# A change to a kernel

A Trainium2 kernel in Tile for eight cores. Each change is traced through the code before it is run; then its result is given, and at the end why.

## The inputs

From the reference program:

~~~python
D_MODEL = 1024
BATCH = 1
SEQ = 256
DEPTH = 2
GRID_W = 64
CTX_LEN = 256
M_HEADS = 4
M_HEAD_DIM = 128
M_WIDTH = M_HEADS * M_HEAD_DIM
M_CHUNK = 128
M_CONV = 5
MLA_HEADS = 8
MLA_Q_RANK = 256
MLA_KV_RANK = 128
MLA_NOPE = 64
MLA_ROPE = 32
MLA_V = 64
MLA_QK = MLA_NOPE + MLA_ROPE
G_HEADS = 8
G_KV_HEADS = 2
G_HEAD_DIM = 64
N_BRANCH = 3
BRANCH_W = 512
D_FF = 2816
Q_BLOCK = 128
ROPE_THETA = 10000.0
EPS = 1e-6
IN_SPLITS = (M_WIDTH, M_WIDTH, M_WIDTH, M_WIDTH, 4 * M_HEADS,
             MLA_Q_RANK, MLA_KV_RANK, MLA_ROPE,
             G_HEADS * G_HEAD_DIM, G_KV_HEADS * G_HEAD_DIM, G_KV_HEADS * G_HEAD_DIM,
             N_BRANCH * D_MODEL)
D_IN = sum(IN_SPLITS)
kernel_name = 'hybrid_mlstm_mla_gqa_prefix_block'
_drawn_inputs = setup_float32
def setup_float32(seed: int = 0) -> dict:
    key = jax.random.key(0)
    ks = jax.random.split(key, 24)
    f32 = jnp.float32
    D = D_MODEL
    def nrm(k, shape, scale):
        return jax.random.normal(k, shape, f32) * scale
    def gain(k, shape):
        return 1.0 + 0.02 * jax.random.normal(k, shape, f32)
    gk = jax.random.split(ks[8], 4)
    b_mgate = jnp.stack([
        nrm(gk[0], (DEPTH, M_HEADS), 0.1),
        jax.random.uniform(gk[1], (DEPTH, M_HEADS), f32, 3.0, 6.0),
        nrm(gk[2], (DEPTH, M_HEADS), 0.1),
        jax.random.uniform(gk[3], (DEPTH, M_HEADS), f32, 3.0, 6.0),
    ], axis=1)
    return {
        'x': nrm(ks[0], (BATCH, SEQ, D), 1.0),
        'c': nrm(ks[1], (BATCH, D), 1.0),
        'ctx': nrm(ks[2], (BATCH, CTX_LEN, D), 1.0),
        'c_ctx': nrm(ks[3], (D,), 1.0),
        'w_mod': nrm(ks[4], (DEPTH, D, 9 * D), 0.5 * D ** -0.5),
        'b_mod': nrm(ks[5], (DEPTH, 9 * D), 0.01),
        'g_norm': gain(ks[6], (DEPTH, 3, D)),
        'w_ffn_in': nrm(ks[7], (DEPTH, 2, D, 2 * D_FF), D ** -0.5),
        'w_ffn_out': nrm(ks[9], (DEPTH, 2, D_FF, D), D_FF ** -0.5),
        'w_in': nrm(ks[10], (DEPTH, D, D_IN), D ** -0.5),
        'b_mgate': b_mgate,
        'w_conv': nrm(ks[11], (DEPTH, M_CONV, 1, 2 * M_WIDTH), M_CONV ** -0.5),
        'g_mhead': gain(ks[12], (DEPTH, M_WIDTH)),
        'g_cq': gain(ks[13], (DEPTH, MLA_Q_RANK)),
        'g_ckv': gain(ks[14], (DEPTH, MLA_KV_RANK)),
        'w_uq': nrm(ks[15], (DEPTH, MLA_Q_RANK, MLA_HEADS * MLA_QK), MLA_Q_RANK ** -0.5),
        'w_ukv': nrm(ks[16], (DEPTH, MLA_KV_RANK, MLA_HEADS * (MLA_NOPE + MLA_V)), MLA_KV_RANK ** -0.5),
        'g_q_mla': gain(ks[17], (DEPTH, MLA_QK)),
        'g_k_mla': gain(ks[18], (DEPTH, MLA_QK)),
        'g_q_gqa': gain(ks[19], (DEPTH, G_HEAD_DIM)),
        'g_k_gqa': gain(ks[20], (DEPTH, G_HEAD_DIM)),
        'w_branch': nrm(ks[21], (DEPTH, N_BRANCH, BRANCH_W, D), BRANCH_W ** -0.5),
        'w_out': nrm(ks[22], (DEPTH, D, D), D ** -0.5),
    }
def setup_float32(seed=0):
    import zlib
    import numpy as np
    out = dict(_drawn_inputs(seed))
    spreads = {}
    factors = {'b_mod': 5.123,
     'g_norm': 8.0,
     'g_mhead': 44.571,
     'g_cq': 8.0,
     'g_ckv': 8.0,
     'g_q_mla': 8.0,
     'g_k_mla': 8.0,
     'g_q_gqa': 8.0,
     'g_k_gqa': 8.0}
    for name, (base, spread) in spreads.items():
        noise = np.random.default_rng([zlib.crc32(name.encode()), seed]).standard_normal(out[name].shape)
        drawn = base * np.exp(spread * noise) if base else spread * noise
        out[name] = __import__('jax').numpy.asarray(drawn.astype(out[name].dtype))
    for name, factor in factors.items():
        out[name] = (out[name] * factor).astype(out[name].dtype)
    return out
def setup_inputs():
    return {k: jnp.asarray(v).astype(jnp.bfloat16) for k, v in setup_float32(0).items()}
~~~

## The kernel

This version passes the check below. Parts that the changes do not touch are left out, as marked.

~~~python
import numpy as np
import concourse.bass as bass
from concourse import mybir
AF = mybir.ActivationFunctionType
ALU = mybir.AluOpType
AX = mybir.AxisListType
BF = mybir.dt.bfloat16
H = mybir.dt.float16
F32 = mybir.dt.float32
I32 = mybir.dt.int32
GRP = [list(range(8))]
EPS = 1e-6
# ... lines 13 to 23 left out
def _tables():
# ... lines 25 to 29 left out
    def cs(inv):
        ang = np.concatenate([rows * inv, cols * inv], axis=-1)
        c, s = np.cos(ang), np.sin(ang)
        C = np.concatenate([c, c], -1)
        S = np.concatenate([-s, s], -1)
        return [a.reshape(2, 128, -1).transpose(1, 0, 2).reshape(128, -1) for a in (C, S)]
    i = np.arange(128)
    ident = np.eye(128)
    up = (i[:, None] <= i[None, :]).astype(np.float32)
    lo = (i[:, None] >= i[None, :]).astype(np.float32)
    gC, gS = cs(inv_g)
    mC, mS = cs(inv_m)
    const = np.concatenate([ident, up, lo, gC, gS, mC, mS], axis=1).astype(np.float32)
    mask = np.zeros((2, 128, 2, 2, 128), np.float32)
# ... lines 44 to 46 left out
            q = 128 * p + i[None, :]
            mask[p, :, 0, j, :] = s <= q
            mask[p, :, 1, j, :] = s >= q
# ... lines 50 to 56 stand in the diff
        cst = es.enter_context(tc.sbuf_pool(name="cst", bufs=1))
        wm = es.enter_context(tc.sbuf_pool(name="wm", bufs=1))
        wf = es.enter_context(tc.sbuf_pool(name="wf", bufs=2))
        wi = es.enter_context(tc.sbuf_pool(name="wi", bufs=1))
# ... lines 61 to 70 left out
        class tmp:
            @staticmethod
            def tile(shape, dt, name):
                n = int(np.prod(shape[1:])) * mybir.dt.size(dt)
                for lim, pool, tag in pools:
                    if n <= lim:
                        return pool.tile(shape, dt, name=name, tag=tag or name)
                raise ValueError(name)
        psA = es.enter_context(tc.psum_pool(name="psA", bufs=6))
        psS = es.enter_context(tc.psum_pool(name="psS", bufs=2))
        def PA(shape, dt=F32):
            return psA.tile(shape, dt, name="pa", tag="pa")
        def PB(shape, dt=F32):
            return psA.tile(shape, dt, name="pa", tag="pa")
        def PS(shape, dt=F32):
            return psS.tile(shape, dt, name="pss", tag="pss")
        last = {}
        def TT(out, a, b, op):
            last["V"] = V.tensor_tensor(out, a, b, op)
        def STT(out, a, s, b, op0, op1):
            last["V"] = V.scalar_tensor_tensor(out, a, s, b, op0, op1)
        def TS(out, a, s1, s2, op0, op1=None):
            if op1 is None:
# ... lines 94 to 109 stand in the diff
                (s,) = cc.sems
                inc = cc.remote_dma_broadcast_einops(dst, src, remote_sem=s, **kw)
                cc.wait_inc(s, inc, acquire=[dst])
        def allgather(dst, src, stream):
            bcast(dst, src, stream, repeat="R p f -> S p R f")
        def gather_tok(dst, src, stream):
            bcast(dst[:].rearrange("p k (r t) -> p k r t", r=8), src[:], stream, repeat="R p k t -> S p k R t")
        def alltoall(dst, src, stream):
            bcast(dst, src, stream, rearrange="R p S f -> S p R f")
        def rsqrt(v, shape, nm):
            y = tmp.tile(shape, F32, name="rq_y" + nm)
            G.tensor_tensor(y[:], v, nhalf[0 : shape[0], 0 : shape[1]], ALU.pow)
# ... lines 122 to 125 left out
        def load(out, in_, depth=None):
# ... lines 127 to 129 left out
            if depth:
                fly = 0
                for e, m in reversed(bulk):
                    fly += m
                    if fly > depth:
                        tc.add_manual_dep(i.ins, e, mybir.DependencyInfo(DC.Sync, DR.DATA), reason="paced load")
# ... lines 136 to 152 left out
        SP.dma_start(out=cv[:, 0, :], in_=ins["c_ctx"][:].rearrange("(p k) -> p k", k=8))
        A.dma_start(out=cv[:, 1, :], in_=ins["c"][0, :].rearrange("(p k) -> p k", k=8))
# ... lines 155 to 161 left out
        A.dma_start(out=tab[:, 0:128], in_=tab_d[:, 0:128])
        A.dma_start(out=xt[0][:], in_=ins["ctx"][0])
        SP.dma_start(out=xt[1][:], in_=ins["x"][0])
        prow = cst.tile([48, 128], BF, name="prow")
        SP.dma_start(out=prow[:], in_=ins["g_norm"][:].rearrange("l n (t c) -> (l n t) c", c=128))
        brow = cst.tile([72, 2, 128], BF, name="brow")
        SP.dma_start(out=brow[:], in_=ins["b_mod"][:].rearrange("l (t c) -> t l c", c=128))
# ... lines 169 to 186 left out
        gC = tab[:, 384:512].rearrange("p (t d) -> p t d", t=2)
        gS = tab[:, 512:640].rearrange("p (t d) -> p t d", t=2)
        mC = tab[:, 640:704].rearrange("p (t d) -> p t d", t=2)
        mS = tab[:, 704:768].rearrange("p (t d) -> p t d", t=2)
        idb = cst.tile([128, 128], BF, name="idb")
        V.tensor_copy(idb[:], ident)
        idh = cst.tile([128, 128], H, name="idh")
# ... lines 194 to 233 left out
        mods = {}
# ... lines 235 to 243 left out
        def finish_mods(l, j0, j1, view):
            n = j1 - j0
            full = cst.tile([128, n, 8, 2], F32, name="mf%d_%d" % (l, j0))
            TT(
                full[:].rearrange("p j t s -> p (j t) s"),
                view,
                bT[:, l, 8 * j0 : 8 * j1].unsqueeze(2).to_broadcast([128, n * 8, 2]),
                ALU.add,
            )
            for j in range(j0, j1):
                v = full[:, j - j0]
                if j % 3 == 1:
                    o = cst.tile([128, 8, 2], F32, name="mA%d_%d" % (l, j))
                    gn = par[:, (l * 3 + j // 3) * 8 : (l * 3 + j // 3) * 8 + 8].unsqueeze(2).to_broadcast([128, 8, 2])
                    STT(o[:], v, 1.0, gn, ALU.add, ALU.mult)
                    mods[l, j] = o[:]
                elif j % 3 == 2:
                    o = cst.tile([128, 8, 2], F32, name="mG%d_%d" % (l, j))
                    TS(o[:], v, 0.5 if j == 5 else 8.0, None, ALU.mult)
                    mods[l, j] = o[:]
                else:
                    mods[l, j] = v
        d01 = mod_mm(lambda k, i: wm01[:, k, 128 * i : 128 * i + 128], 2, "a")
        finish_mods(0, 0, 2, d01[:].rearrange("p r (i s) -> p (r i) s", s=2))
        def small_params():
            load(tab[:, 128:NT], tab_d[:, 128:NT])
            prow2 = cst.tile([26, 128], BF, name="prow2")
# ... lines 271 to 277 left out
            gm_q = cst.tile([128, 2, 2, 96], BF, name="gmq")
            gg_q = cst.tile([128, 2, 2, 64], BF, name="ggq")
# ... lines 280 to 284 left out
            bgr = cst.tile([128, 2, 4, 4], BF, name="bgr")
            load(bgr[:], ins["b_mgate"][:].unsqueeze(0).to_broadcast([128, 2, 4, 4]))
            maskf = tmp.tile([128, 512], F32, name="maskf")
            load(maskf[:], mask_d[bass.ds(pid % 2, 1), :, :].rearrange("o p f -> p (o f)"))
            return prow2, gm_q, gg_q, gmh, bgr, maskf
        def small_compute(prow2, bgr, maskf):
            bg = cst.tile([128, 2, 4], F32, name="bg")
            V.tensor_copy(bg[:].rearrange("p l (g o) -> p (l g) o", o=1), bgr[:].rearrange("p l g h -> p (l g) h")[:, :, bass.ds(h_v, 1)])
            maskb = cst.tile([128, 2, 2, 128], H, name="maskb")
            V.tensor_copy(maskb[:].rearrange("p a b c -> p (a b c)"), maskf[:])
            pt2 = PS([128, 26], BF)
            PE.transpose(pt2[:], prow2[:], idb[0:26, 0:26])
            par2 = cst.tile([128, 26], F32, name="par2")
            V.tensor_copy(par2[:], pt2[:])
            return bg, maskb, par2
        def load_mixer(l):
            W = {}
            wqk = wi.tile([128, 8, 2, 128], BF, name="wqk")
# ... lines 303 to 335 left out
        def prep_mixer(l, W):
            V.tensor_copy(
                W["wt"][:, :, 192:196].unsqueeze(3),
                W["wg16"][:].rearrange("p k (g h) -> p k g h", g=4)[:, :, :, bass.ds(h_v, 1)],
            )
            for qk in range(2):
                for j in range(5):
                    c = 6 + 10 * qk + 5 * l + j
                    TS(W["dg"][:, qk, j, :], idb[:], par2[:, c : c + 1], None, ALU.mult)
        SN = ("c", "l")
        def tok_rsqrt(ps, n, nm):
            v = tmp.tile([32, n], F32, name="nv" + nm)
            TS(v[:], ps, EPS, None, ALU.add)
            r = rsqrt(v[:], [32, n], nm)
            return r
        def tok_bcast(r, n):
            pb = PS([128, n, 32])
            for i in range(n):
                mm(pb[:, i, :], r[:, i : i + 1].to_broadcast([32, 128]), ident[0:32, 0:32], True, True)
            return pb
        def norm_gen(s, Aj, Bj, out, key):
            xs = x[s]
            sq = tmp.tile([128, 8, 32], BF, name="sq")
# ... lines 359 to 370 stand in the diff
            h = act.tile([128, 8, 32], H, name="h" + SN[s])
            TT(h[:], t[:], Bj[:, :, s : s + 1].to_broadcast([128, 8, 32]), ALU.add)
# ... lines 373 to 383 stand in the diff
            t = tmp.tile([128, 8, 32], F32, name="ru")
            TT(t[:], ps[:], mods[gate][:, :, s : s + 1].to_broadcast([128, 8, 32]), ALU.mult)
            TT(x[s][:], x[s][:], t[:], ALU.add)
            if nxt:
                yield from norm_gen(s, mods[nxt[0], nxt[1] + 1], mods[nxt[0], nxt[1]], out, key)
        def out_proj(s, lhs, n_k, rhs, out, key, act_evac):
            src = act.tile([128, 8, 8, 32], H, name="osrc")
            for d2 in range(4):
# ... lines 392 to 395 left out
                o = src[:, :, 2 * d2 : 2 * d2 + 2, :].rearrange("p r e t -> p e r t")
                i = ps[:].rearrange("p e (r t) -> p e r t", r=8)
                if d2 in act_evac:
                    A.copy(o, i)
                else:
                    V.tensor_copy(o, i)
# ... lines 402 to 408 stand in the diff
            u = act.tile([128, 3, 256], H, name="u")
            for m in range(3):
                M = 128 if m < 2 else 96
                ps = PA([128, 2, 256])
                for ab in range(2):
                    for k in range(8):
                        mm(
                            ps[0:M, ab, :],
                            w1[:, k, ab, 128 * m : 128 * m + M],
                            hall[:, k, :],
                            k == 0,
# ... lines 420 to 432 stand in the diff
            yield from out_proj(s, lhs, 3, lambda k: u[0 : (128 if k < 2 else 96), k, :], out, key, (0, 1, 3))
        def latents_gen(l, s, hs, W, lat):
            h = hs[s][0]
            ps = PS([128, 4, 32])
            for m in range(4):
                M = 128 if m < 3 else 32
                for k in range(8):
                    mm(ps[0:M, m, :], W["wl"][:, k, 128 * m : 128 * m + M], h[:, k, :], k == 0, k == 7)
            sq = tmp.tile([128, 3, 32], BF, name="lsq")
            A.activation(sq[:, 0:2], ps[:, 0:2, :], AF.Square, scale=1.0 / 16)
            A.activation(sq[:, 2], ps[:, 2, :], AF.Square, scale=128 ** -0.5)
            lr = tmp.tile([128, 3, 32], F32, name="lr")
            A.copy(lr[:], ps[:, 0:3, :])
# ... lines 446 to 458 stand in the diff
                STT(lt[:, m, :], lr[:, m, :], par2[:, c : c + 1], r[:, 0 if m < 2 else 1, :], ALU.mult, ALU.mult)
# ... lines 460 to 466 stand in the diff
            V.memset(zp[:, :, 0:2], 0.0)
            V.memset(zp[:, :, 258:260], 0.0)
            ps = PA([128, 2, 256])
            qks = (1, 0) if queries else (1,)
            lo = 0 if queries else 1
            for qk in qks:
# ... lines 473 to 485 stand in the diff
            if queries:
                qT = act1.tile([128, 128], H, name="qT" + SN[s])
# ... lines 488 to 494 stand in the diff
            gt = act1.tile([128, 2, 4], F32, name="gt" + SN[s])
            V.memset(v1[:, :, 128:129], CQ)
            xn = act.tile([128, 2, 2, 64], F32, name="gxn")
            sq = tmp.tile([128, 2, 2, 64], F32, name="gsq")
            pts = []
            R[s].update(v1=v1, gv=gv, gt=gt)
            for t in range(2):
                pt_ = PA([128, 324])
                for k in range(8):
                    mm(pt_[:], hs[s][1][:, k, 128 * t : 128 * t + 128], W["wt"][:, k, :], k == 0, k == 7)
                A.activation(sq[:, t], pt_[:, 196:324].rearrange("p (a d) -> p a d", a=2), AF.Square, scale=0.125)
                TT(gt[:, t, :], pt_[:, 192:196], bg[:, l, :], ALU.add)
                A.activation(v1[:, t, 0:128], pt_[:, 0:128], AF.Copy, scale=CQ)
# ... lines 508 to 524 stand in the diff
                for a in range(2):
                    STT(dst[:, t, a, :], pts[t][:, d * a : d * a + d], r[:, 2 * t + a : 2 * t + a + 1], gain[:, a, :], ALU.mult, ALU.mult)
            n = d - o
            if s == 1:
                hf = n // 2
# ... lines 530 to 539 stand in the diff
            return xb
        def qk_T(s, xb, d, nm, queries):
            ps = PB([128, 2, 256], H)
            lo = 0 if queries else 1
            for a in range(lo, 2):
                for t in range(2):
                    tr(ps[0:d, a, 128 * t : 128 * t + 128], xb[:, t, a, :], idh[:])
            qkT = act1.tile([128, 2, 256], H, name=nm + "qkT" + SN[s])
            A.copy(qkT[0:d, lo:2], ps[0:d, lo:2])
            return qkT[0:d, 0, :], qkT[0:d, 1, :]
        def mla_gen(l, s, lat, W, queries, R):
            lall = lat[s]
            xn = act.tile([128, 2, 2, 96], F32, name="mxn")
            sq = tmp.tile([128, 2, 2, 96], F32, name="msq")
            mv = act1.tile([128, 2, 64], H, name="mv" + SN[s])
            pts = []
            for t in range(2):
                ps = PB([128, 256])
                def L(c, n=128):
                    return lall[0:n, c, 128 * t : 128 * t + 128]
                mm(ps[:, 0:96], L(0), W["wuq"][:, 0, :], True, False)
                mm(ps[:, 0:96], L(1), W["wuq"][:, 1, :], False, True)
                mm(ps[:, 96:160], L(2), W["wukv"][:, 0:64], True, True)
                mm(ps[:, 160:192], L(3, 32), idh[0:32, 0:32], True, True)
                mm(ps[:, 192:256], L(2), W["wukv"][:, 64:128], True, True)
# ... lines 565 to 575 stand in the diff
            scale = 64 ** -0.5 if hd == "g" else 96 ** -0.5
            nk = 256 * len(st)
            nj = nk // 128
            pT = act.tile([128, 4, 256], H, name="pT")
            pes = []
            for t in range(2):
                ps = PB([128, 512])
                for i, ks in enumerate(st):
                    mm(ps[:, 256 * i : 256 * i + 256], q[:, 128 * t : 128 * t + 128], R[ks][hd + "k"], True, True)
                mx = tmp.tile([128, 1], F32, name="amx")
                V.reduce_max(mx[:], ps[:, 0:nk], AX.X)
                nm = tmp.tile([128, 1], F32, name="anm")
                TS(nm[:], mx[:], -scale, None, ALU.mult)
# ... lines 589 to 607 stand in the diff
                mm(po[lo : lo + 64, :], R[st[j // 2]][hd + "v"][:, j % 2, :], pT[:, j, :], j == 0, j == nj - 1)
# ... lines 609 to 615 stand in the diff
            f = tmp.tile([128, 2, 2], F32, name="mg_f")
            fv = gt[:].rearrange("p t (d g) -> p g d t", g=2)
            ab = tmp.tile([128, 2, 2], F32, name="mg_ab")
            A.activation(ab[:], fv[:, 1], AF.Abs)
            ex = tmp.tile([128, 2, 2], F32, name="mg_ex")
# ... lines 621 to 626 stand in the diff
                V.memset(pre[:], 0.0)
            else:
                V.tensor_copy(pre[:], prev["ftot"][:].unsqueeze(2).to_broadcast([128, 2, 2]))
            TT(pre[:, 0, 1:2], pre[:, 0, 1:2], f[:, 0, 0:1], ALU.add)
# ... lines 631 to 637 stand in the diff
                mm(pb[:, d, :], onesf[:], pre[:, d, :], False, True)
            bb = act1.tile([128, 2, 2], F32, name="bb" + SN[s])
# ... lines 640 to 652 stand in the diff
            i1 = 0.0 if prev is None else prev["M"][:, 1, 0:1]
# ... lines 654 to 660 stand in the diff
            g = gs[s]
            nk = 2 * len(st)
            qT = R[s]["qT"]
            pm = PS([128, 2])
            mo = tmp.tile([1, 2, 128], F32, name="ml_mo")
            V.tensor_copy(mo[:], g["M"][0:1, :, own])
# ... lines 667 to 669 left out
            TT(mc[:].unsqueeze(2), pm[:].unsqueeze(2), g["b"][:, :, bass.ds(p_v, 1)], ALU.add)
            mn = tmp.tile([128, 2], F32, name="ml_mn")
            TS(mn[:], mc[:], -1.0, 80.0, ALU.mult, ALU.min)
            em = tmp.tile([128, 2], F32, name="ml_em")
            A.activation(em[:], mn[:], AF.Exp)
            pS = PB([128, 4, 128])
# ... lines 676 to 682 stand in the diff
                    for t in range(2):
                        e, w = (G, own_g) if d == 1 and t == 1 else (V, own)
                        e.tensor_scalar(
                            D[:, 2 * i + t, :], g["M"][:, d, w], gs[ks]["c"][:, d, t : t + 1], 0.0, ALU.subtract, ALU.max
# ... lines 687 to 692 stand in the diff
                ATs.append(AT)
            yield S()
            po = PS([128, 128])
            for k in range(8):
# ... lines 697 to 707 stand in the diff
                pn = PS([128, 129])
                for j in range(nk):
                    mm(pn[:], AT[:, j, :], R[st[j // 2]]["v1"][:, j % 2, :], j == 0, j == nk - 1)
                dn = tmp.tile([128, 1], F32, name="ml_dn")
                TS(dn[:], pn[:, 128:129], -1.0, em[:, d : d + 1], ALU.mult, ALU.max)
                TT(dn[:], dn[:], pn[:, 128:129], ALU.max)
                rc = tmp.tile([128, 1], F32, name="ml_rc")
                V.reciprocal(rc[:], dn[:])
# ... lines 716 to 722 stand in the diff
            hh = hd[1]
# ... lines 724 to 740 stand in the diff
                for k in range(8):
                    mm(pg_[:], W["wgt"][:, k, n, :], hs[s][1][:, k, :], k == 0, k == 7)
# ... lines 743 to 749 stand in the diff
                pp = PA([128, 256])
                if n == 0:
                    for hh in range(4):
                        mm(pp[:].rearrange("p (r t) -> p r t", r=2), W["wbm"][:, hh, :], ys[s][1][:, 2 * hh : 2 * hh + 2, :], hh == 0, hh == 3)
                else:
                    lo = 0 if n == 1 else 64
                    for r in range(8):
                        mm(pp[:], W["wbag"][lo : lo + 64, r, :], ys[s][2][lo : lo + 64, r, :], r == 0, r == 7)
                pr = tmp.tile([128, 256], F32, name="mpr%d" % n)
                STT(pr[:], gth[s, n][:], 1.0, pp[:], ALU.add, ALU.mult)
                if acc is None:
                    acc = pr
                else:
# ... lines 763 to 826 stand in the diff
        HS = [{} for _ in range(6)]
        SRC = [{} for _ in range(6)]
        R = [{0: {}, 1: {}} for _ in range(2)]
        LAT, GS, GTH, YS = ([{}, {}] for _ in range(4))
        W, P = {}, {}
        def add_mixer(l, st):
            E = lambda *k: ["%s%d%d" % (n, l, s) for n, s in k]
            for s in range(2):
                q = l == 0 or s == 1
                pr, pq = 1 - s, s
                h = ["hall%d%d" % (st, s), "prep%d" % l]
                add(3 + pq, lambda s=s: latents_gen(l, s, HS[st], W[l], LAT[l]), ["own%d%d" % (st, s), "prep%d" % l])
# ... lines 839 to 845 stand in the diff
                    yag = xch.tile([128, 8, 256], H, name="yag" + SN[s])
                    YS[l][s] = (src_, ym, yag)
                    ss = range(s + 1)
                    add(30 + pr, lambda s=s: gate_gen(l, s, HS[st], W[l], GTH[l]), h)
                    add(8 + pr, lambda s=s: ml_gen(l, s, R[l], GS[l], HS[st], W[l], YS[l]), E(*[(n, i) for i in ss for n in ("K", "Q", "gt")]), high=True)
                    add(10 + pr, lambda s=s: att_gen(l, s, "g", R[l], YS[l]), E(*[("g", i) for i in ss]))
                    add(10 + pr, lambda s=s: att_gen(l, s, "m", R[l], YS[l]), E(*[("m", i) for i in ss]) + E(("dg", s)))
                    add(1 + pr, lambda s=s: merge_gen(l, s, W[l], YS[l], GTH[l], SRC[st], "%d%d" % (st, s)), E(("G", s), ("yg", s)))
        def add_ffn(st, w, s):
            add(20, lambda: ffn_gen(s, HS[st], w, SRC[st], "%d%d" % (st, s)), ["hall%d%d" % (st, s)])
# ... lines 856 to 865 stand in the diff
                ev["hall0%d" % s] = 25.8 + 2.8 * s
            prow2, gm_q, gg_q, gmh, bgr, maskf = small_params()
            W[0] = load_mixer(0)
            pace[0] = 1
            w1w2[0, 1] = load_ffn(0, 1)
            add(1, lambda: mod_gen(lambda k, i: wm28[:, k, 128 * i : 128 * i + 128], 7, "b", 0, 2, 9), at=31.0)
            for s in range(2):
# ... lines 873 to 882 stand in the diff
                for kh in range(8):
                    load(
                        wm1[:, kh : kh + 1, :],
                        ins["w_mod"][1, :, bass.ds(pid * 1152, 1152)].rearrange("(p k) c -> p k c", k=8)[:, kh : kh + 1, :],
# ... lines 887 to 890 left out
            add(35, lambda: load_gen(load_wm1), ["G00"])
            add(19, lambda: mod_gen(lambda k, i: wm1[:, k, 128 * i : 128 * i + 128], 9, "c", 1, 0, 9), ["src11"])
# ... lines 893 to 896 left out
                add_ffn(3, (1, 0), s)
                add_trans(3, s, (1, 2), (1, 3))
# ... lines 899 to 907 stand in the diff
            add_trans(4, 1, (1, 5), (1, 6))
            add_ffn(5, (1, 1), 1)
# ... lines 910 to 914 left out
        for k in range(8):
            PE.transpose(pso[:, k, :], xo[:, k, :], idb[:])
# ... lines 917 to 920 left out
        SP.dma_start(out=outs[0][0].rearrange("(r i) d -> i r d", i=32), in_=fin[:])
~~~

## The check

Each version is built for the chip and then run in the instruction-level simulator with its race detector on. The run must end, and the outputs must be finite and agree with the reference within bounds. A version can fail by a data race, a semaphore race, a deadlock, NaN or inf, wrong values, a read of memory that it has not written, or a refusal by the build. The simulator fills memory that was never written with NaN and refuses most reads of bytes that still belong to an earlier tile. Tile gives a tile its slot at its first write; tiles of one tag take their slots in the order in which the code first writes them, while other ready work may be reordered; a deadlock over slots is found when the kernel is built.

## Change 1, to the kernel above

~~~diff
--- before.py
+++ after.py
@@ -50,7 +50,53 @@
     return const, mask.reshape(2, 128, 512)
 def kernel(tc, ins, outs):
     nc = tc.nc
-    V, A, G, PE, SP = nc.vector, nc.scalar, nc.gpsimd, nc.tensor, nc.sync
+    PE, SP = nc.tensor, nc.sync
+    clk = dict(PE=25.8, V=25.8, A=25.8, G=25.8, t=25.8, last="PE", start=25.8, table="e")
+    SWITCH = {AF.Ln: "l", AF.Exp: "e", AF.Tanh: "e"}
+    def spend(e, cost):
+        if e == "PE":
+            s = max(clk["PE"], clk["start"])
+        else:
+            s = max(clk[e], clk["t"] + (0.2 if clk["last"] != e else 0.08))
+        clk[e] = s + cost
+        clk["t"] = max(clk["t"], clk[e]) if e == "PE" else clk[e]
+        clk["last"] = e
+    def size(ap):
+        return int(np.prod(ap.shape[1:]))
+    def half(*aps):
+        return all(mybir.dt.size(x.dtype) == 2 and "PSUM" not in str(type(x.tensor)) for x in aps if hasattr(x, "dtype"))
+    class Engine:
+        def __init__(self, eng, name):
+            self.eng, self.name = eng, name
+        def __getattr__(self, op):
+            f = getattr(self.eng, op)
+            if op in ("dma_start", "partition_id", "remote_dma_broadcast_einops"):
+                return f
+            def call(*a, **k):
+                r = f(*a, **k)
+                n = max(size(x) for x in a[:2] if hasattr(x, "shape"))
+                if self.name == "V":
+                    if op == "memset":
+                        c = 0.01
+                    elif op == "tensor_tensor_scan":
+                        c = 0.0025 * n
+                    else:
+                        c = 0.065 + n * (0.0004 if half(*a[:2]) else 0.00104)
+                elif self.name == "A":
+                    c = 0.05 + n * 0.00083
+                    if op == "activation":
+                        want = SWITCH.get(a[2])
+                        if want and want != clk["table"]:
+                            clk["table"] = want
+                            c += 1.28
+                else:
+                    c = 0.05 + n * (0.0053 if op == "tensor_scalar" else 0.0021)
+                    if len(a) > 3 and a[3] == ALU.pow:
+                        c = 0.33 + 0.164 * n
+                spend(self.name, c)
+                return r
+            return call
+    V, A, G = Engine(nc.vector, "V"), Engine(nc.scalar, "A"), Engine(nc.gpsimd, "G")
     from contextlib import ExitStack
     es = ExitStack()
     with es:
@@ -94,16 +140,15 @@
                 V.tensor_scalar(out, a, s1, None, op0)
             else:
                 V.tensor_scalar(out, a, s1, s2, op0, op1)
-        clk = dict(pe=25.8, cost=0.0)
         ev = {}
         def mm(out, l, r, start, stop):
-            n = int(np.prod(r.shape[1:])) * 0.00047 * (4 if r.dtype == F32 else 1)
-            clk["cost"] += max(0.03, n)
+            n = size(r) * 0.00051 * (4 if r.dtype == F32 else 1)
+            spend("PE", max(0.027, n))
             PE.matmul(out, l, r, start=start, stop=stop)
-        def S(lat=0.0, needs=(), **sets):
-            return lat, needs, sets
+        def S(lat=0.0, needs=(), hold=0, want=1, **sets):
+            return lat, needs, sets, hold, want
         def tr(out, i, ident_):
-            clk["cost"] += 0.06
+            spend("PE", 0.107)
             PE.transpose(out, i, ident_)
         def bcast(dst, src, stream, **kw):
             with tc.collective(replica_groups=GRP, shared_outs=[dst], sems=1, stream=stream) as cc:
@@ -359,12 +404,12 @@
             A.activation(sq[:], xs[:], AF.Square, scale=1.0 / 32)
             xa = tmp.tile([128, 8, 32], F32, name="xa")
             G.tensor_tensor(xa[:], xs[:], Aj[:, :, s : s + 1].to_broadcast([128, 8, 32]), ALU.mult)
-            yield S(1.6)
+            yield S(0.1)
             ps = PS([32, 1])
             for k in range(8):
                 mm(ps[:], sq[:, k, :], onb[:, 0:1], k == 0, k == 7)
             r = tok_rsqrt(ps[:], 1, "n")
-            yield S(1.5)
+            yield S(0.1)
             pb = tok_bcast(r, 1)
             t = tmp.tile([128, 8, 32], F32, name="nt")
             TT(t[:], xa[:], pb[:].to_broadcast([128, 8, 32]), ALU.mult)
@@ -373,11 +418,11 @@
             hall = xch.tile([128, 8, 256], H, name="hall" + SN[s])
             gather_tok(hall, h, SN[s])
             out[s] = (h, hall)
-            yield S(**{"own" + key: 1.0, "hall" + key: 3.6})
+            yield S(**{"own" + key: 0.0, "hall" + key: 2.9})
         def trans_gen(s, src, gate, nxt, out, key):
             dst = xch.tile([128, 8, 256], H, name="rs" + SN[s], tag="yag" + SN[s])
             alltoall(dst[:], src[s][:], SN[s])
-            yield S(2.6, needs=["mods%d" % gate[0]] + (["mods%d" % nxt[0]] if nxt else []))
+            yield S(2.9, needs=["mods%d" % gate[0]] + (["mods%d" % nxt[0]] if nxt else []))
             ps = PS([128, 8, 32])
             for r in range(8):
                 mm(ps[:].rearrange("p k t -> p (k t)"), idh[:], dst[:, r, :], r == 0, r == 7)
@@ -402,7 +447,7 @@
                 if d2 < 3:
                     yield S()
             out[s] = src[:].rearrange("p r k t -> p r (k t)")
-            yield S(**{"src" + key: 0.7})
+            yield S(**{"src" + key: 0.0})
         def ffn_gen(s, h, w, out, key):
             hall = h[s][1]
             w1, w2 = w1w2[w]
@@ -420,13 +465,14 @@
                             k == 7,
                         )
                     if ab == 0:
-                        yield S()
+                        yield S(hold=1, want=0)
                 th = tmp.tile([128, 256], F32, name="fth")
                 A.activation(th[0:M], ps[0:M, 0, :], AF.Tanh, scale=0.5)
+                yield S(hold=1, want=0)
                 t1 = tmp.tile([128, 256], F32, name="ft1")
                 STT(t1[0:M], th[0:M], 1.0, ps[0:M, 0, :], ALU.add, ALU.mult)
                 STT(u[0:M, m, :], t1[0:M], 1.0 / 32, ps[0:M, 1, :], ALU.mult, ALU.mult)
-                yield S(1.1 if m == 2 else 0.0)
+                yield S()
             def lhs(k, d):
                 M = 128 if k < 2 else 96
                 return w2[0:M, k, 128 * d : 128 * d + 128]
@@ -446,13 +492,13 @@
             lt = act1.tile([128, 4, 32], H, name="lt" + SN[s])
             G.memset(lt[:, 3, :], 0.0)
             V.tensor_copy(lt[0:32, 3, :], ps[0:32, 3, :])
-            yield S(0.9)
+            yield S(0.1)
             p2 = PS([32, 2])
             mm(p2[:, 0:1], sq[:, 0, :], onb[:, 0:1], True, False)
             mm(p2[:, 0:1], sq[:, 1, :], onb[:, 0:1], False, True)
             mm(p2[:, 1:2], sq[:, 2, :], onb[:, 0:1], True, True)
             rt = tok_rsqrt(p2[:], 2, "l")
-            yield S(1.5)
+            yield S(0.1)
             r = tok_bcast(rt, 2)
             for m in range(3):
                 c = 2 * l + m if m < 2 else 4 + l
@@ -460,7 +506,7 @@
             lall = xch.tile([128, 4, 256], H, name="lall" + SN[s])
             gather_tok(lall, lt, SN[s])
             lat[s] = lall
-            yield S(**{"lall%d%d" % (l, s): 3.4})
+            yield S(**{"lall%d%d" % (l, s): 2.3})
         CQ = 0.25 * 128 ** -0.5
         def qk_gen(l, s, hs, W, queries, R):
             zp = act.tile([128, 2, 260], H, name="zp")
@@ -473,13 +519,14 @@
                 for k in range(8):
                     mm(ps[:, qk, :], W["wqk"][:, k, qk, :], hs[s][1][:, k, :], k == 0, k == 7)
             A.copy(zp[:, lo:2, 2:258], ps[:, lo:2, :])
-            yield S(0.9)
+            yield S(0.1)
             pc = PA([128, 2, 256])
             for qk in qks:
                 for j in range(5):
                     mm(pc[:, qk, :], W["dg"][:, qk, j, :], zp[:, qk, j : j + 256], j == 0, j == 4)
             th = tmp.tile([128, 2, 256], F32, name="cth")
             A.activation(th[:, lo:2, :], pc[:, lo:2, :], AF.Tanh, scale=0.5)
+            yield S(0.1, hold=1, want=0)
             kT = act1.tile([128, 256], H, name="kT" + SN[s])
             STT(kT[:], th[:, 1, :], 1.0, pc[:, 1, :], ALU.add, ALU.mult)
             R[s]["kT"] = kT
@@ -488,7 +535,7 @@
                 own = bass.ds(p_v * 128, 128)
                 STT(qT[:], th[:, 0, own], 1.0, pc[:, 0, own], ALU.add, ALU.mult)
                 R[s]["qT"] = qT
-            yield S(**{"Q%d%d" % (l, s): 1.4})
+            yield S(**{"Q%d%d" % (l, s): 0.0})
         def tm_gen(l, s, hs, W, queries, R):
             v1 = act1.tile([128, 2, 129], H, name="v1" + SN[s])
             gv = act1.tile([128, 2, 64], H, name="gv" + SN[s])
@@ -508,17 +555,18 @@
                 V.tensor_copy(gv[:, t, :], pt_[:, 128:192])
                 pts.append(pt_[:, 196:324])
                 if t == 0:
-                    yield S()
-            xb = qk_norm(s, pts, sq, xn, gg_q[:, l], 64, 0, gC, gS, "g")
-            yield S(3.5 + 1.5 * s, **{"gt%d%d" % (l, s): 0.8})
+                    yield S(hold=1)
+            xb = yield from qk_norm(s, pts, sq, xn, gg_q[:, l], 64, 0, gC, gS, "g")
+            yield S(0.1, **{"gt%d%d" % (l, s): 0.0})
             R[s]["gq"], R[s]["gk"] = qk_T(s, xb, 64, "g", queries)
-            yield S(**{"g%d%d" % (l, s): 0.9})
-        def qk_norm(s, pts, sq, xn, gain, d, o, C, S, nm):
+            yield S(**{"g%d%d" % (l, s): 0.0})
+        def qk_norm(s, pts, sq, xn, gain, d, o, Ct, St, nm):
             vs = tmp.tile([128, 4], F32, name="gvs" + nm)
             V.tensor_reduce(vs[:], sq[:].rearrange("p t a d -> p (t a) d"), AX.X, ALU.add)
             v = tmp.tile([128, 4], F32, name="gvv" + nm)
             TS(v[:], vs[:], EPS, None, ALU.add)
             r = rsqrt(v[:], [128, 4], nm)
+            yield S(0.1, hold=2, want=0)
             xb = act.tile([128, 2, 2, d], H, name=nm + "xb")
             dst = xb if s == 0 else xn
             for t in range(2):
@@ -530,10 +578,10 @@
                 t1 = tmp.tile([128, 2, 2, n], F32, name=nm + "r1")
                 t2 = tmp.tile([128, 2, 2, n], F32, name=nm + "r2")
                 for t in range(2):
-                    Cb = C[:, t, :].unsqueeze(1).to_broadcast([128, 2, n])
+                    Cb = Ct[:, t, :].unsqueeze(1).to_broadcast([128, 2, n])
                     TT(t1[:, t], xn[:, t, :, o:d], Cb, ALU.mult)
-                    TT(t2[:, t, :, 0:hf], xn[:, t, :, o + hf : d], S[:, t, 0:hf].unsqueeze(1).to_broadcast([128, 2, hf]), ALU.mult)
-                    TT(t2[:, t, :, hf:n], xn[:, t, :, o : o + hf], S[:, t, hf:n].unsqueeze(1).to_broadcast([128, 2, hf]), ALU.mult)
+                    TT(t2[:, t, :, 0:hf], xn[:, t, :, o + hf : d], St[:, t, 0:hf].unsqueeze(1).to_broadcast([128, 2, hf]), ALU.mult)
+                    TT(t2[:, t, :, hf:n], xn[:, t, :, o : o + hf], St[:, t, hf:n].unsqueeze(1).to_broadcast([128, 2, hf]), ALU.mult)
                 TT(xb[:, :, :, o:d], t1[:], t2[:], ALU.add)
                 if o:
                     A.copy(xb[:, :, :, 0:o], xn[:, :, :, 0:o])
@@ -565,11 +613,11 @@
                 A.activation(sq[:, t], ps[:, 0:192].rearrange("p (a d) -> p a d", a=2), AF.Square, scale=96 ** -0.5)
                 A.copy(mv[:, t, :], ps[:, 192:256])
                 pts.append(ps)
-            xb = qk_norm(s, pts, sq, xn, gm_q[:, l], 96, 64, mC, mS, "m")
+            xb = yield from qk_norm(s, pts, sq, xn, gm_q[:, l], 96, 64, mC, mS, "m")
             R[s]["mv"] = mv
-            yield S(4.0 + 1.5 * s)
+            yield S(0.1)
             R[s]["mq"], R[s]["mk"] = qk_T(s, xb, 96, "m", queries)
-            yield S(**{"m%d%d" % (l, s): 0.9})
+            yield S(**{"m%d%d" % (l, s): 0.0})
         def att_gen(l, s, hd, R, ys):
             st = [0] if s == 0 else [0, 1]
             q = R[s][hd + "q"]
@@ -589,19 +637,20 @@
                 pe = att.tile([128, 512], H, name="ape")
                 sm = tmp.tile([128, 1], F32, name="asm")
                 A.activation(pe[:, 0:nk], ps[:, 0:nk], AF.Exp, bias=nm[:], scale=scale, accum_out=sm[:])
+                yield S(0.1)
                 rc = tmp.tile([128, 1], F32, name="arc")
                 V.reciprocal(rc[:], sm[:])
                 di = att.tile([128, 128], H, name="adi")
                 TS(di[:], idh[:], rc[:], None, ALU.mult)
                 pes.append((pe, di))
-                yield S(2.4 * t)
+                yield S(0.1)
             for t in range(2):
                 pe, di = pes[t]
                 pp = PB([128, 4, 128])
                 for j in range(nj):
                     mm(pp[:, j, :], pe[:, 128 * j : 128 * j + 128], di[:], True, True)
                 A.copy(pT[:, 0:nj, 128 * t : 128 * t + 128], pp[:, 0:nj, :])
-                yield S(0.8 * t)
+                yield S(0.1)
             lo = 64 if hd == "g" else 0
             po = PS([128, 256])
             for j in range(nj):
@@ -609,7 +658,7 @@
             yo, yag = ys[s][0][lo : lo + 64, 128:384], ys[s][2][lo : lo + 64]
             A.copy(yo, po[lo : lo + 64, :])
             allgather(yag, yo, SN[s])
-            yield S(**{"y%s%d%d" % (hd, l, s): 2.8, "d%s%d%d" % (hd, l, s): 0.0})
+            yield S(**{"y%s%d%d" % (hd, l, s): 2.3, "d%s%d%d" % (hd, l, s): 0.0})
         def mg_gen(l, s, R, gs):
             gt = R[s]["gt"]
             prev = gs.get(s - 1)
@@ -621,6 +670,7 @@
             A.activation(ex[:], ab[:], AF.Exp, scale=-1.0)
             ln = tmp.tile([128, 2, 2], F32, name="mg_ln")
             A.activation(ln[:], ex[:], AF.Ln, bias=onesf[:, 0:1])
+            yield S(0.1)
             STT(f[:], fv[:, 1], 0.0, ln[:], ALU.min, ALU.subtract)
             pre = tmp.tile([128, 2, 2], F32, name="mg_pre")
             if prev is None:
@@ -631,7 +681,7 @@
             TT(pre[:, 1, 0:1], pre[:, 1, 0:1], f[:, 1, 1:2], ALU.add)
             ftot = act1.tile([128, 2], F32, name="ftot" + SN[s])
             TT(ftot[:], f[:, :, 0], f[:, :, 1], ALU.add)
-            yield S(4.5)
+            yield S(0.1)
             pb = PS([128, 2, 2])
             for d in range(2):
                 mm(pb[:, d, :], upT if d == 0 else loT, f[:, d, :], True, False)
@@ -640,13 +690,14 @@
             V.tensor_copy(bb[:], pb[:])
             cc = act1.tile([128, 2, 2], F32, name="cc" + SN[s])
             TT(cc[:], fv[:, 0], bb[:], ALU.subtract)
-            yield S(0.7)
+            yield S(0.1)
             pr = PB([128, 2, 256])
             for d in range(2):
                 for t in range(2):
                     mm(pr[:, d, 128 * t : 128 * t + 128], cc[:, d, t : t + 1].to_broadcast([128, 128]), ident, True, True)
             cr = tmp.tile([128, 2, 256], F32, name="mg_cr")
             A.copy(cr[:], pr[:])
+            yield S(0.1)
             M = xch.tile([128, 2, 256], F32, name="mM" + SN[s])
             i0 = 0.0 if prev is None else prev["M"][:, 0, 255:256]
             V.tensor_tensor_scan(M[:, 0, :], cr[:, 0, :], cr[:, 0, :], i0, ALU.max, ALU.max)
@@ -654,7 +705,7 @@
             rv = cr[:, 1, ::-1]
             V.tensor_tensor_scan(M[:, 1, ::-1], rv, rv, i1, ALU.max, ALU.max)
             gs[s] = dict(M=M, c=cc, b=bb, ftot=ftot)
-            yield S(**{"K%d%d" % (l, s): 2.2})
+            yield S(**{"K%d%d" % (l, s): 0.0})
         def ml_gen(l, s, R, gs, hs, W, ys):
             own, own_g, own_p = bass.ds(p_v * 128, 128), bass.ds(p_g * 128, 128), bass.ds(p_p * 128, 128)
             st = [0] if s == 0 else [0, 1]
@@ -676,7 +727,7 @@
             for i, ks in enumerate(st):
                 for t in range(2):
                     mm(pS[:, 2 * i + t, :], R[ks]["kT"][:, 128 * t : 128 * t + 128], qT[:], True, True)
-            ATs = []
+            ATs, Es = [], []
             for d in range(2):
                 D = tmp.tile([128, 4, 128], F32, name="ml_D")
                 for i, ks in enumerate(st):
@@ -687,6 +738,10 @@
                         )
                 E = tmp.tile([128, 4, 128], H, name="ml_E")
                 A.activation(E[:, 0:nk], D[:, 0:nk], AF.Exp, scale=-1.0)
+                Es.append(E)
+            yield S(0.1, hold=1, want=0)
+            for d in range(2):
+                E = Es[d]
                 TT(E[:, nk - 2 : nk], E[:, nk - 2 : nk], maskb[:, d], ALU.mult)
                 AT = att.tile([128, 4, 128], BF, name="ml_A")
                 TT(AT[:, 0:nk], E[:, 0:nk], pS[:, 0:nk], ALU.mult)
@@ -697,11 +752,12 @@
                 mm(po[:], hs[s][1][:, k, own_p], W["wo"][:, k, :], k == 0, k == 7)
             to = tmp.tile([128, 128], F32, name="ml_to")
             A.activation(to[:], po[:], AF.Tanh, scale=0.5)
+            yield S(0.1)
             sg = tmp.tile([128, 128], F32, name="ml_sg")
             TS(sg[:], to[:], 0.5, 0.5, ALU.mult, ALU.add)
             gg = act.tile([128, 128], F32, name="ml_gg")
             TT(gg[:], sg[:], gmh[:, l, :], ALU.mult)
-            yield S(2.0 + s)
+            yield S(0.1)
             hd = []
             for d in range(2):
                 AT = ATs[d]
@@ -716,7 +772,7 @@
                 hh = tmp.tile([128, 128], F32, name="ml_h%d" % d)
                 if d == 0:
                     TS(hh[:], pn[:, 0:128], rc[:], None, ALU.mult)
-                    yield S(1.0)
+                    yield S(0.1)
                 else:
                     STT(hh[:], pn[:, 0:128], rc[:], hd[0][:], ALU.mult, ALU.add)
                 hd.append(hh)
@@ -724,17 +780,19 @@
             sq = tmp.tile([128, 128], F32, name="ml_sq")
             vs = tmp.tile([128, 1], F32, name="ml_vs")
             A.activation(sq[:], hh[:], AF.Square, scale=128 ** -0.5, accum_out=vs[:])
+            yield S(0.1)
             v = tmp.tile([128, 1], F32, name="ml_v")
             TS(v[:], vs[:], EPS, None, ALU.add)
             r = rsqrt(v[:], [128, 1], "h")
+            yield S(0.1)
             y = tmp.tile([128, 128], H, name="ml_y")
             STT(y[:], hh[:], r, gg[:], ALU.mult, ALU.mult)
-            yield S(3.0)
+            yield S(0.1)
             pt_ = PS([128, 128], H)
             tr(pt_[:], y[:], idh[:])
             V.tensor_copy(ys[s][0][:, 0:128], pt_[:])
             allgather(ys[s][1][:], ys[s][0][:, 0:128], SN[s])
-            yield S(**{"yM%d%d" % (l, s): 2.8})
+            yield S(**{"yM%d%d" % (l, s): 2.3})
         def gate_gen(l, s, hs, W, gth):
             for n in range(3):
                 pg_ = PA([128, 256])
@@ -743,7 +801,7 @@
                 th = xch.tile([128, 256], F32, name="gth%d" % n + SN[s])
                 A.activation(th[:], pg_[:], AF.Tanh, scale=0.5)
                 gth[s, n] = th
-                yield S(**({"G%d%d" % (l, s): 0.5} if n == 2 else {}))
+                yield S(**({"G%d%d" % (l, s): 0.0} if n == 2 else {}))
         def merge_gen(l, s, W, ys, gth, src, key):
             acc = None
             for n in (2, 1, 0):
@@ -763,64 +821,56 @@
                     nx = act.tile([128, 256], H, name="mT") if n == 0 else tmp.tile([128, 256], F32, name="mt01")
                     TT(nx[:], acc[:], pr[:], ALU.add)
                     acc = nx
-                yield S(1.0 if n == 0 else 0.0, needs={2: ["ym%d%d" % (l, s)], 1: ["yM%d%d" % (l, s)], 0: []}[n])
+                yield S(needs={2: ["ym%d%d" % (l, s)], 1: ["yM%d%d" % (l, s)], 0: []}[n])
             mT = acc
             yield from out_proj(s, lambda k, d: W["wout"][:, 128 * d : 128 * d + 128], 1, lambda k: mT[:], src, key, (0, 2))
         def run(g):
             for _ in g:
                 pass
         active = []
-        def add(prio, g, needs=(), at=0.0, high=False, after=False):
-            active.append(dict(prio=prio, f=g, g=None, needs=list(needs), ready=at, high=high, after=after))
-        warm = [False]
-        wtile = None
-        def keep_warm(n):
-            for _ in range(n):
-                PE.matmul(wtile[:], idh[:], wsrc[:], start=True, stop=True)
+        def add(prio, g, needs=(), at=0.0, high=False, after=False, want=1):
+            active.append(dict(prio=prio, f=g, g=None, needs=list(needs), ready=at, hold=0, want=want))
         def step(a):
             from contextlib import nullcontext
-            start = max(clk["pe"], when(a))
-            idle = start - clk["pe"]
-            if idle > 0.6 and warm[0]:
-                keep_warm(int(0.7 * min(idle, 4.0) / 0.22))
-            clk["cost"] = 0.0
+            start = max(clk["PE"], when(a))
+            clk["start"] = clk["t"] = when(a)
+            clk["last"] = "PE"
             if a["g"] is None:
                 a["g"] = a["f"]()
                 if a["prio"] == 20:
                     a["prio"] = 19
-            with tc.high_priority() if a["high"] else nullcontext():
-                with tc.issue_after(last["V"].ins) if a["after"] else nullcontext():
-                    try:
-                        lat, needs, sets = next(a["g"])
-                    except StopIteration:
-                        active.remove(a)
-                        return
-            end = start + clk["cost"]
-            if clk["cost"]:
-                clk["pe"] = end
+            try:
+                lat, needs, sets, a["hold"], a["want"] = next(a["g"])
+            except StopIteration:
+                active.remove(a)
+                return
+            end = clk["t"]
             a["ready"], a["needs"] = end + lat, list(needs)
             for k, d in sets.items():
                 ev[k] = end + d
         def when(a):
+            if a["want"] and a["want"] > 6 - sum(b["hold"] for b in active):
+                return None
             if any(n not in ev for n in a["needs"]):
                 return None
             return max([a["ready"]] + [ev[n] for n in a["needs"]])
+        def pick(c):
+            return (max(when(c), clk["PE"]), c["prio"])
         def drive():
             while active:
-                c = [(max(when(a), clk["pe"]), a["prio"], i) for i, a in enumerate(active) if when(a) is not None]
+                c = [pick(a) + (i,) for i, a in enumerate(active) if when(a) is not None]
                 assert c, [(a["needs"], a["prio"]) for a in active]
                 step(active[min(c)[2]])
         def until(k):
             while not all(n in ev for n in k):
-                c = [(max(when(a), clk["pe"]), a["prio"], i) for i, a in enumerate(active) if when(a) is not None]
+                c = [pick(a) + (i,) for i, a in enumerate(active) if when(a) is not None]
                 assert c, [(a["needs"], a["prio"]) for a in active]
                 step(active[min(c)[2]])
         def mod_gen(wt, n, nm, l, j0, j1):
             d = mod_mm(wt, n, nm)
-            yield S(4.5)
-            with tc.issue_after(last["V"].ins):
-                finish_mods(l, j0, j1, d[:].rearrange("p r (i s) -> p (r i) s", s=2))
-            yield S(**{"mods%d" % l: 0.5})
+            yield S(2.5)
+            finish_mods(l, j0, j1, d[:].rearrange("p r (i s) -> p (r i) s", s=2))
+            yield S(**{"mods%d" % l: 0.0})
         def load_gen(f):
             f()
             yield S()
@@ -839,7 +889,7 @@
                 add(4 + pq, lambda s=s, q=q: tm_gen(l, s, HS[st], W[l], q, R[l]), h)
                 add(6 + pq, lambda s=s, q=q: qk_gen(l, s, HS[st], W[l], q, R[l]), h)
                 add(1 + pq, lambda s=s: mg_gen(l, s, R[l], GS[l]), E(("gt", s)) + (E(("K", 0)) if s else []), high=True)
-                add(2 + pq, lambda s=s, q=q: mla_gen(l, s, LAT[l], W[l], q, R[l]), ["lall%d%d" % (l, s)])
+                add(2 + pq, lambda s=s, q=q: mla_gen(l, s, LAT[l], W[l], q, R[l]), ["lall%d%d" % (l, s)], want=2)
                 if q:
                     src_ = act1.tile([128, 384], H, name="ys" + SN[s])
                     ym = xch.tile([128, 8, 128], H, name="ym" + SN[s])
@@ -856,10 +906,7 @@
         def add_trans(st, s, gate, nxt):
             k = "%d%d" % (st, s)
             add(0, lambda: trans_gen(s, SRC[st], gate, nxt, HS[st + 1] if nxt else None, "%d%d" % (st + 1, s)), ["src" + k], high=True)
-        wsrc = cst.tile([128, 512], H, name="wsrc")
-        V.memset(wsrc[:], 0.0)
-        warm[0] = False
-        PEO = tc.manual_schedule(engines={mybir.EngineType.PE})
+        PEO = tc.manual_schedule(engines={mybir.EngineType.PE, mybir.EngineType.DVE, mybir.EngineType.Activation})
         with PEO:
             for s in range(2):
                 run(norm_gen(s, mods[0, 1], mods[0, 0], HS[0], "0%d" % s))
@@ -873,10 +920,9 @@
                 add_ffn(0, (0, 0), s)
                 add_trans(0, s, (0, 2), (0, 3))
             until(["src01"])
-            with tc.issue_after(last["V"].ins):
-                bg, maskb, par2 = small_compute(prow2, bgr, maskf)
-                prep_mixer(0, W[0])
-            ev["prep0"] = clk["pe"]
+            bg, maskb, par2 = small_compute(prow2, bgr, maskf)
+            prep_mixer(0, W[0])
+            ev["prep0"] = clk["PE"]
             add_mixer(0, 1)
             wm1 = wm.tile([128, 8, 1152], BF, name="wmb2", tag="wmb")
             def load_wm1():
@@ -899,9 +945,8 @@
             until(["src10", "src11"])
             W[1] = load_mixer(1)
             until(["src30", "hall31"])
-            with tc.issue_after(last["V"].ins):
-                prep_mixer(1, W[1])
-            ev["prep1"] = clk["pe"]
+            prep_mixer(1, W[1])
+            ev["prep1"] = clk["PE"]
             add_mixer(1, 4)
             until(["src31"])
             w1w2[1, 1] = load_ffn(1, 1)
~~~

### Trace

1. The diff in order.
 - Header: `V`, `A`, `G` become an `Engine` proxy that forwards a call and advances `clk`; `spend`, `size`, `half` are new.
 - `mm`, `tr`, `S`: costs move to `spend`; `S` returns five fields, adding `hold` and `want`.
 - norm, trans, out_proj, latents, attention, gate: delays change; attention, `mg_gen` and `ml_gen` gain yields.
 - `ffn_gen`, `qk_gen`, `tm_gen`, `qk_norm`, `ml_gen`: yields while a tile of tag `pa` (6 slots) is live, marked `hold`.
 - `qk_norm` becomes a generator; its table arguments become `Ct`, `St`.
 - `ml_gen`: both `ml_E` tiles are written before either is masked.
 - Scheduler: `issue_after`, `high_priority` and `keep_warm` go; `when` gates on `want`; `mla_gen` is added with `want=2`.
 - `manual_schedule` covers PE, DVE and Activation instead of PE only; `wsrc` goes.

2. Proxy. Is every call forwarded with unchanged arguments? `r = f(*a, **k)` then `return r`: yes, so `last["V"]` still holds an instruction. `n = max(size(x) for x in a[:2] if hasattr(x, "shape"))` raises on a call without a positional tensor. The printed calls `tensor_tensor`, `tensor_copy`, `memset`, `activation`, `copy`, `tensor_tensor_scan` and `reduce_max` all pass tensors first. DMA starts and `partition_id` return before the wrapper. `SWITCH.get(a[2])` needs a positional function, and every printed activation has one. For `pow`, `len(a) > 3 and a[3]` fits `G.tensor_tensor(y[:], v, nhalf..., ALU.pow)`. Calls in omitted lines cannot be checked. On the printed ones the proxy changes no operand, engine or memory.

3. Names. Does any printed line still use `clk["pe"]` or `clk["cost"]`? `ev["prep0"] = clk["PE"]` and `ev["prep1"]` are converted, as are `step`, `drive` and `until`. Does `S` collide inside `qk_norm`? The old parameter `S` would shadow the function at `yield S(0.1, hold=2, want=0)`; the rename to `St` removes that, and all six uses are converted. Both callers use `yield from`, so `xb` is the returned tile, not a generator. `run` ignores yielded values, so five fields do it no harm; `step` unpacks five, and every printed yield goes through `S`. This holds.

4. Program order on three engines. PE, DVE and ACT now issue in code order. The Trainium skill's PSUM page calls the Scalar, Vector and GpSimd queues strict FIFO, so a waiting instruction at the head holds those behind it. Data dependencies always point backwards in code order and cannot form a cycle. In this kernel only slots can: a first write waiting for a tile whose last reader is later in code. So each live tile across a yield must be counted.

5. Tag `pa`, 6 slots. Are holds complete?
 - ffn, m=0: `ps` allocated, after ab=0 `hold=1, want=0`; after the tanh the same; the two STTs read `ps`, then `S()` gives hold 0. m=1 and m=2 repeat, M=96 last.
 - qk: the first `ps` is read by `A.copy` before the yield; `pc` is read by the tanh, held 1, then by the STTs.
 - tm: after t=0, hold 1, want 1; t=1 takes the second; `hold=2, want=0` in `qk_norm`; the STTs finish both, then hold 0 and one tile for `qk_T`.
 - mla: two tiles in the first step, gated by `want=2`; then hold 2.
 - attention: scores are read by `reduce_max` and the exp before the yield; `pp` is copied before its yield.
 - ml: `pS` held 1, then read by both `TT(AT...)`; the next yield drops it.
 Example: tm s=0 at 2, tm s=1 at 2, qk at 1, ffn at 1 gives 6; any `want=1` returns None, but each such holder with `want=0` can run. Can all be blocked? The only holder wanting more is tm after t=0, two of them with one each, leaving four slots for the rest; another four held slots belong to generators with want 0. So a runnable holder exists. The count closes.

6. Tag `pss`, 2 slots. Is one live across a yield? `norm_gen`'s `ps` is read inside `tok_rsqrt`, `pb` by the `TT`; latents copies all four columns before yielding; `mg_gen` copies `pb` to `bb`; `po` in ml is read by the tanh before the new yield; `pn` is read by the TS before `yield S(0.1)` at d=0. `d` from `mod_mm` is used after a yield, with omitted allocation, as earlier. The printed ones close. PSUM total stays 8 banks.

7. The moved `ml_E`. E0 and E1 are both written by ACT, then V masks them after a yield. With one slot, E1 would wait on V's read of E0, behind whatever other generators emit there; two slots per generator suffice, four for both streams together. `ml_E` is 4·128·2 = 1024 bytes per partition, but the tmp pools and tags are omitted lines, so its slot count cannot be formed. The same holds for `asm`, `fth`, `pT` and `ape`, which cross yields while up to two attention generators, one per stream, run at once in layer 0. `pT` was already across its yield. This remains open, not shown.

8. Removed ordering. `issue_after` and `high_priority` only steered issue order; the language tracks dependencies itself, so no wait goes with them. `wsrc` and `wtile` have no other printed reader: `warm[0]` was only ever set False.

9. Values. Masking E0 after E1 is written uses `Es[d]`, so the mask `maskb[:, d]` still pairs with its own E. The scan, the denominator and the norm keep their operands. GpSimd's `D` slice with `own_g` keeps its engine and its SBUF operands. No new bytes are read before a write: `sm` is written by the exp's `accum_out` before `V.reciprocal` after the yield.

10. Collectives: consumers wait in code order after the issuing code, and the event times only pick an order, identical on every core, since the host loop uses no core id. No cross-core cycle follows.

11. Weighing. No certain fault appears. The riskiest access is a tile held across the new yields under three in-order engines; for PSUM it is closed by `if a["want"] and a["want"] > 6 - sum(b["hold"] for b in active)`. For the tmp, act and att pools the deciding sizes are omitted, so a slot deadlock at build is the leading alternative. The forecast is that it passes.

Verdict before the run: it passes the check (chance of passing: 60 in 100).

### Result

The version passed the check.

## Why change 1 passed

A near version deadlocked:

~~~text
concourse.bass_interp.DeadlockException: Deadlock detected!
Tile wqk_1774 (needed by I-1787, InstDMACopy from kernel.py::172) is waiting for a slot of tag 'wqk' (without tag= or offset=, a tile's tag is its name) of pool 'wi' (bufs=1); all of that tag's slots are held by wqk_325.
Tile pa_1035 (needed by I-1036, InstMatmult from kernel.py::147) is waiting for a slot of tag 'pa' (without tag= or offset=, a tile's tag is its name) of pool 'psA' (bufs=6); all of that tag's slots are held by pa_1011, pa_1027, pa_898, pa_965, pa_973, pa_987.
If the tiles on a line above must be live at the same time, raise bufs= for their tag or give some of them another tag.
[cut]
~~~

From that version to this one:

~~~diff
--- before.py
+++ after.py
@@ -146,6 +146,6 @@
             spend("PE", max(0.027, n))
             PE.matmul(out, l, r, start=start, stop=stop)
-        def S(lat=0.0, needs=(), **sets):
-            return lat, needs, sets
+        def S(lat=0.0, needs=(), hold=0, want=1, **sets):
+            return lat, needs, sets, hold, want
         def tr(out, i, ident_):
             spend("PE", 0.107)
@@ -466,8 +466,8 @@
                         )
                     if ab == 0:
-                        yield S()
+                        yield S(hold=1, want=0)
                 th = tmp.tile([128, 256], F32, name="fth")
                 A.activation(th[0:M], ps[0:M, 0, :], AF.Tanh, scale=0.5)
-                yield S()
+                yield S(hold=1, want=0)
                 t1 = tmp.tile([128, 256], F32, name="ft1")
                 STT(t1[0:M], th[0:M], 1.0, ps[0:M, 0, :], ALU.add, ALU.mult)
@@ -527,5 +527,5 @@
             th = tmp.tile([128, 2, 256], F32, name="cth")
             A.activation(th[:, lo:2, :], pc[:, lo:2, :], AF.Tanh, scale=0.5)
-            yield S(0.1)
+            yield S(0.1, hold=1, want=0)
             kT = act1.tile([128, 256], H, name="kT" + SN[s])
             STT(kT[:], th[:, 1, :], 1.0, pc[:, 1, :], ALU.add, ALU.mult)
@@ -556,5 +556,5 @@
                 pts.append(pt_[:, 196:324])
                 if t == 0:
-                    yield S()
+                    yield S(hold=1)
             xb = yield from qk_norm(s, pts, sq, xn, gg_q[:, l], 64, 0, gC, gS, "g")
             yield S(0.1, **{"gt%d%d" % (l, s): 0.0})
@@ -567,5 +567,5 @@
             TS(v[:], vs[:], EPS, None, ALU.add)
             r = rsqrt(v[:], [128, 4], nm)
-            yield S(0.1)
+            yield S(0.1, hold=2, want=0)
             xb = act.tile([128, 2, 2, d], H, name=nm + "xb")
             dst = xb if s == 0 else xn
@@ -740,5 +740,5 @@
                 A.activation(E[:, 0:nk], D[:, 0:nk], AF.Exp, scale=-1.0)
                 Es.append(E)
-            yield S(0.1)
+            yield S(0.1, hold=1, want=0)
             for d in range(2):
                 E = Es[d]
@@ -829,6 +829,6 @@
                 pass
         active = []
-        def add(prio, g, needs=(), at=0.0, high=False, after=False):
-            active.append(dict(prio=prio, f=g, g=None, needs=list(needs), ready=at))
+        def add(prio, g, needs=(), at=0.0, high=False, after=False, want=1):
+            active.append(dict(prio=prio, f=g, g=None, needs=list(needs), ready=at, hold=0, want=want))
         def step(a):
             from contextlib import nullcontext
@@ -841,5 +841,5 @@
                     a["prio"] = 19
             try:
-                lat, needs, sets = next(a["g"])
+                lat, needs, sets, a["hold"], a["want"] = next(a["g"])
             except StopIteration:
                 active.remove(a)
@@ -850,4 +850,6 @@
                 ev[k] = end + d
         def when(a):
+            if a["want"] and a["want"] > 6 - sum(b["hold"] for b in active):
+                return None
             if any(n not in ev for n in a["needs"]):
                 return None
@@ -888,5 +890,5 @@
                 add(6 + pq, lambda s=s, q=q: qk_gen(l, s, HS[st], W[l], q, R[l]), h)
                 add(1 + pq, lambda s=s: mg_gen(l, s, R[l], GS[l]), E(("gt", s)) + (E(("K", 0)) if s else []), high=True)
-                add(2 + pq, lambda s=s, q=q: mla_gen(l, s, LAT[l], W[l], q, R[l]), ["lall%d%d" % (l, s)])
+                add(2 + pq, lambda s=s, q=q: mla_gen(l, s, LAT[l], W[l], q, R[l]), ["lall%d%d" % (l, s)], want=2)
                 if q:
                     src_ = act1.tile([128, 384], H, name="ys" + SN[s])
~~~

The easiest place to break is tag `pa`: `psA` has `bufs=6`, and the change puts PE, DVE and Activation in code order while generators yield with `pa` tiles unread. The rule comes from the code and the message: a `pa` matmul whose slots are all held waits for reads emitted later. If those reads stand on in-order queues behind work that needs this matmul, nothing moves.

The near version shows this. `pa_1035`, needed by InstMatmult I-1036, finds six named tiles holding the tag. That version emits any ready generator without counting. The likely holders are tiles kept across yields in `ffn_gen`, `qk_gen`, `tm_gen`, `qk_norm` and `ml_gen`; the message does not name the generators. The `wqk` line is likely a follower: layer 1's load waits while layer 0's reads of `wqk_325` have not issued.

Here each such yield declares its tiles, up to `hold=2, want=0`, and `mla_gen` starts with `want=2`. The line `if a["want"] and a["want"] > 6 - sum(b["hold"] for b in active)` then refuses a generator that would overrun. If all six are held, at most two holders are `tm_gen` at `hold=1`; the other four or more slots belong to `want=0` holders with no `needs`, so one can always run.

On a chip. No chip run of this version is shown, and a pass in the simulator leaves that open.

The trace in hindsight. The forecast was right. Step 5 decided it: its list of holders matches the printed yields, 2 + 2 + 1 + 1 gives 6, and the `when` test leaves a `want=0` holder runnable.

Step 3 miscounts: in `qk_norm` the table arguments are read in three places, `Ct` once and `St` twice, not six. All three are converted, so its conclusion stands. 

Steps 2, 6 and 7 rested partly on left-out lines: unprinted engine calls, the tile behind `mod_mm`, and the slot counts of the pools behind `tmp`, `act` and `att`. The result settles step 7's open doubt for this check: the tiles crossing the new yields, `ml_E` among them, cause no deadlock with the unseen pool sizes. It also settles step 6's doubt about `d`. Step 5 is further supported by the near version, where the undeclared tiles did fill the tag.

To carry over. When a change puts several engines in code order and interleaves generators, list for each yield the PSUM tiles still unread, and check that the scheduler's count covers every one and that, with all slots held, some holder can finish without a new slot.
